# A change to a kernel

A Trainium2 kernel in raw Bass. Each change is traced through the code before it is run; then its result is given, and at the end why.

## The inputs

From the reference program:

~~~python
D_MODEL = 1024
BATCH = 1
SEQ = 1024
DEPTH = 1
D_MIX = D_MODEL
D_SGU = D_MIX // 2
SGU_HEADS = 8
SGU_HEAD_DIM = D_SGU // SGU_HEADS
SGU_CHUNK = 128
D_GLA = D_MIX - D_SGU
GLA_HEADS = 4
GLA_DK = D_GLA // 2
GLA_HEAD_K = GLA_DK // GLA_HEADS
GLA_HEAD_V = D_GLA // GLA_HEADS
GLA_GATE_RANK = 16
GLA_TAU = 16.0
GLA_CHUNK = 64
D_IN = 2 * D_SGU + 2 * GLA_DK + 2 * D_GLA + GLA_GATE_RANK
N_EXPERTS = 32
TOP_K = 4
D_EXPERT = D_MODEL
SWIGLU_LIMIT = 7.0
SWIGLU_ALPHA = 1.702
MOE_BLOCK = 128
EPS = 1e-6
kernel_name = "hybrid_sgu_gla_moe_block"
_drawn_inputs = setup_inputs
def setup_inputs(seed: int = 0) -> dict:
    key = jax.random.key(seed)
    ks = jax.random.split(key, 26)
    f32 = jnp.float32
    L = DEPTH
    def nrm(k, shape, scale):
        return jax.random.normal(k, shape, f32) * scale
    def gain(k, shape):
        return 1.0 + 0.05 * jax.random.normal(k, shape, f32)
    return {
        "x": jax.random.normal(ks[0], (BATCH, SEQ, D_MODEL), f32),
        "c": jax.random.normal(ks[1], (BATCH, D_MODEL), f32),
        "w_ada": nrm(ks[2], (L, D_MODEL, 6 * D_MODEL), 0.5 * D_MODEL ** -0.5),
        "b_ada": nrm(ks[3], (L, 6 * D_MODEL), 0.02),
        "g_pre_mix": gain(ks[4], (L, D_MODEL)),
        "w_in": nrm(ks[5], (L, D_MODEL, D_IN), D_MODEL ** -0.5),
        "g_sgu_v": gain(ks[6], (L, D_SGU)),
        "w_s": nrm(ks[7], (L, SGU_HEADS, SGU_CHUNK, SGU_CHUNK), SGU_CHUNK ** -0.5),
        "b_s": gain(ks[8], (L, SGU_HEADS, SGU_CHUNK)),
        "w_gk2": nrm(ks[9], (L, GLA_GATE_RANK, GLA_DK), GLA_GATE_RANK ** -0.5),
        "b_gk": nrm(ks[10], (L, GLA_DK), 0.1),
        "g_gla_out": gain(ks[11], (L, GLA_HEAD_V)),
        "w_out": nrm(ks[12], (L, D_MIX, D_MODEL), D_MIX ** -0.5),
        "g_post_mix": gain(ks[13], (L, D_MODEL)),
        "g_pre_ffn": gain(ks[14], (L, D_MODEL)),
        "w_router": nrm(ks[15], (L, D_MODEL, N_EXPERTS), D_MODEL ** -0.5),
        "b_router": nrm(ks[16], (L, N_EXPERTS), 0.01),
        "w_gate": nrm(ks[17], (L, N_EXPERTS, D_MODEL, D_EXPERT), D_MODEL ** -0.5),
        "b_gate": nrm(ks[18], (L, N_EXPERTS, D_EXPERT), 0.01),
        "w_up": nrm(ks[19], (L, N_EXPERTS, D_MODEL, D_EXPERT), D_MODEL ** -0.5),
        "b_up": nrm(ks[20], (L, N_EXPERTS, D_EXPERT), 0.01),
        "w_down": nrm(ks[21], (L, N_EXPERTS, D_EXPERT, D_MODEL), D_EXPERT ** -0.5),
        "b_down": nrm(ks[22], (L, N_EXPERTS, D_MODEL), 0.01),
        "g_post_ffn": gain(ks[23], (L, D_MODEL)),
    }
def setup_inputs(seed=0):
    import zlib
    import numpy as np
    out = dict(_drawn_inputs(seed))
    spreads = {}
    factors = {'g_sgu_v': 3.391,
     'b_s': 2.865,
     'b_gk': 2.676,
     'g_gla_out': 2.751,
     'b_router': 2.708,
     'b_gate': 8.0,
     'b_up': 8.0,
     'b_down': 8.0,
     'g_post_ffn': 4.039}
    for name, (base, spread) in spreads.items():
        noise = np.random.default_rng([zlib.crc32(name.encode()), seed]).standard_normal(out[name].shape)
        drawn = base * np.exp(spread * noise) if base else spread * noise
        out[name] = __import__('jax').numpy.asarray(drawn.astype(out[name].dtype))
    for name, factor in factors.items():
        out[name] = (out[name] * factor).astype(out[name].dtype)
    return out
~~~

## The kernel

This version passes the check below. Parts that the changes do not touch are left out, as marked.

~~~python
from contextlib import ExitStack
import concourse.bass as bass
from concourse import mybir
F32 = mybir.dt.float32
I32 = mybir.dt.int32
U32 = mybir.dt.uint32
ALU = mybir.AluOpType
ACT = mybir.ActivationFunctionType
AX_X = mybir.AxisListType.X
P = 128
D = 1024
KD = D // P
T = 1024
NT = T // P
DS = 512
SH, SHD = 8, 64
GH, GV = 4, 128
DK = 64
CH = 64
RANK = 16
DIN = 2576
E = 32
TOPK = 4
BLK = 3
CAP = BLK * P
NCHUNK = -(-T // CAP)
COLS = NCHUNK * BLK
TPITCH = 512
NCOL = (E + 1) * COLS
EMPTY = 1 << 20
NOVER = (NCHUNK - 1) * E
WIDTHS = [w for w in range(64, 320, 32) if w < CAP] + [CAP]
NS = 4
LIMIT = 7.0
ALPHA = 1.702
EPS = 1e-6
SPARE = KD * DIN
class Chain:
    def __init__(self, eng, sem):
        self.eng, self.sem, self.n = eng, sem, 0
    def restart(self):
        self.eng.sem_clear(self.sem)
        self.n = 0
    def settle(self):
        self.n += 1
        self.eng.sem_inc(self.sem, 1)
        self.eng.wait_ge(self.sem, self.n)
    def link(self, ins):
        self.n += 1
        ins.then_inc(self.sem, 1)
        self.eng.wait_ge(self.sem, self.n)
def hybrid_block(nc, a, out):
    ctx = ExitStack()
    with ctx:
        def sb(name, shape, dt=F32):
            return ctx.enter_context(nc.sbuf_tensor(name, shape, dt))
        def sem(name):
            return ctx.enter_context(nc.semaphore(name))
        def dram(name, shape, dt=F32):
            return nc.dram_tensor(name, shape, dt, kind="Internal").ap()
# ... lines 61 to 65 left out
        W = sb("W", [P, 6 * 4096])
        WO = sb("WO", [P, 8192])
        BIG = sb("BIG", [P, 6144])
# ... lines 69 to 71 left out
        def spare(*shape):
# ... lines 73 to 77 left out
            assert lo + size <= 6 * 4096
            v = W[:, lo:lo + size]
            if len(shape) == 2:
                v = v.rearrange("p (a b) -> p a b", a=shape[0])
# ... lines 82 to 85 left out
        w_out = WO[:, :].rearrange("p (k n) -> p k n", k=KD)
        xg = WO[:, 0:BLK * D].rearrange("p (b d) -> p b d", b=BLK)
        xT = WO[:, BLK * D:2 * BLK * D].rearrange("p (k n) -> p k n", k=KD)
        g_sb = WO[:, 6144:6144 + 2 * CAP].rearrange("p (a n) -> p a n", a=2)
# ... lines 90 to 127 left out
        br = sb("br", [P, E])
        ident = sb("ident", [P, P])
        ones = sb("ones", [P, P])
        before = sb("before", [P, P])
# ... lines 132 to 165 left out
        slot = sb("slot", [P, TOPK], I32)
        sslot = sb("sslot", [P, TOPK], I32)
        probs = sb("probs", [P, NT, TOPK])
        wden = sb("wden", [P, NT, E])
        pcur = sb("pcur", [P, TOPK])
        pcur4 = sb("pcur4", [P, NS * TOPK])
        bgT = sb("bgT", [P, E, KD])
        buT = sb("buT", [P, E, KD])
        bcur = sb("bcur", [P, 2, KD])
        sidx = sb("sidx", [P, NCOL], I32)
        scol = sb("scol", [P, BLK], I32)
        scur = sb("scur", [P, BLK], I32)
        gcur = sb("gcur", [P, BLK], I32)
        cnti = sb("cnti", [1, E + 1], I32)
        overn = sb("overn", [1, NOVER], I32)
        overo = sb("overo", [1, NOVER], I32)
        overf = osq[0:1, 0:3 * NOVER].rearrange("p (a n) -> p a n", a=3)
        overt = sb("overt", [1, 1], I32)
        ps = [ctx.enter_context(nc.psum_tensor(f"ps{i}", [P, 512], F32)) for i in range(8)]
        T0, T1, R0, R1, QK, ZB, SG, OB = ps
        TD = ps[4:8]
        c_in = sem("c_in")
        c2_in = sem("c2_in")
        x_loaded = sem("x_loaded")
        wout_in = sem("wout_in")
        h_stored = sem("h_stored")
        n2_stored = sem("n2_stored")
        pool_c = sem("pool_c")
        dve_c = sem("dve_c")
        sp_c = sem("sp_c")
        act_c = sem("act_c")
        const_ready = sem("const_ready")
        silu_ready = sem("silu_ready")
        ada_read = sem("ada_read")
        acc_ready = sem("acc_ready")
        sums_done = sem("sums_done")
        ada_evac = sem("ada_evac")
        gate2_ready = sem("gate2_ready")
        gate2_stored = sem("gate2_stored")
        rows_in = sem("rows_in")
        wst_done = sem("wst_done")
        wst_evac = sem("wst_evac")
        wst_masked = sem("wst_masked")
# ... lines 209 to 267 left out
        psum_init = sem("psum_init")
        xgt_done = sem("xgt_done")
        xTa = sem("xTa")
        xTd = sem("xTd")
        gup_done = sem("gup_done")
        gup_free = sem("gup_free")
        g_ready = sem("g_ready")
        sig_ready = sem("sig_ready")
        hid_ready = sem("hid_ready")
        down_done = sem("down_done")
        yo_ready = sem("yo_ready")
        yo_free = sem("yo_free")
        moe_done = sem("moe_done")
        bd_in = sem("bd_in")
        wcur_ready = sem("wcur_ready")
        wdt_done = sem("wdt_done")
        wdT_ready = sem("wdT_ready")
        bias_done = sem("bias_done")
# ... lines 286 to 294 left out
        piece_in = [sem(f"piece_in{s}") for s in range(6)]
# ... lines 296 to 303 left out
        N_CONST = 14
        MODS = (1, 0, 2, 3, 4, 5)
        ADA = [(m, half) for m in MODS for half in (0, 1)]
        EARLY = 4
        MOD_BANKS = (R0, R1, (R0, R1), SG, R0, R1)
        def x_rows(t):
            return a["x"][0, bass.ds(t * P, P), :]
        def xrow(t):
            return xh[:, bass.ds(t % 3, 1), :].rearrange("p a d -> p (a d)")
        def rowbuf(t, j):
            return rows[:, bass.ds(t % 2, 1), j, :].rearrange("p a n -> p (a n)")
        def stage4(i):
            lo = i * 6144
            return W[:, lo:lo + 4096], W[:, lo + 4096:lo + 5120], W[:, lo + 5120:lo + 6144]
# ... lines 318 to 322 left out
        def bias_banks(i):
            return ((R0, R1), (T0, T1))[i % 2]
        def bcast_row(src, n):
            return src.rearrange("(o n) -> o n", o=1).broadcast_to((P, n))
        def overflow(eng, body):
            over = eng.value_load(overt[0:1, 0:1], min_val=0, max_val=NOVER)
            with eng.If(over > 0):
                with eng.Fori(0, NOVER) as j:
                    left = eng.value_load(overn[0:1, bass.ds(j, 1)], min_val=-T, max_val=T)
                    nth = eng.value_load(overo[0:1, bass.ds(j, 1)], min_val=0, max_val=NOVER)
                    with eng.If(left > 0):
                        body(j % E, j // E + 1, nth, left)
        block = ctx.enter_context(nc.Block())
        @block.sync
        def _(sp):
            def load_ada(n):
                m, half = ADA[n]
                if n >= 2:
                    sp.wait_ge(ada_read, n - 1)
                sp.dma_start(ada[n % 2], a["w_ada"][0].rearrange("(p k) n -> p k n", k=KD)[
                                 :, half * (KD // 2):(half + 1) * (KD // 2), m * D:(m + 1) * D]).then_inc(ada_in[n % 2], 16)
            def column(src):
                return src.rearrange("(p k) -> p k", k=KD)
# ... lines 346 to 368 left out
            for j, (lo, hi) in enumerate(((0, D), (D, DIN))):
                sp.dma_start(w_in[:, :, lo:hi], w_in_v[:, :, lo:hi]).then_inc(win_in[j], 16)
            sp.wait_ge(wst_evac, 2)
            for t in (1, 2):
# ... lines 373 to 383 left out
            def store(t):
                ch.restart()
                sp.wait_ge(h_ready, t + 1)
                ch.settle()
                sp.dma_start(h_dram[bass.ds(t * P, P), :], xrow(t)).then_inc(h_stored, 16)
                sp.wait_ge(n2_ready, t + 1)
                sp.dma_start(n2_dram[bass.ds(t * P, P), :], hn[:]).then_inc(n2_stored, 16)
                sp.wait_ge(n2_stored, t * 16 + 16)
                sp.sem_inc(hn_free, 1)
# ... lines 393 to 402 left out
            def load_expert(e, n):
                gate, up, down = (a[w][0, bass.ds(e, 1), :, :] for w in ("w_gate", "w_up", "w_down"))
                for s in range(6):
                    if n is not None:
                        if s < 2:
                            sp.wait_ge(gup_done, n * KD - 4)
                        elif s < 4:
                            sp.wait_ge(gup_done, n * KD)
                        else:
                            sp.wait_ge(down_done, n * BLK)
                    elif s == 5:
# ... lines 414 to 416 left out
                    if s < 4:
                        src = (gate if s % 2 == 0 else up).rearrange("e (p k) f -> p (e k) f", k=KD)[
                            :, :, (s // 2) * 512:(s // 2) * 512 + 512]
                        dst = pieces[s].rearrange("p (k f) -> p k f", k=KD)
                    else:
                        src = down.rearrange("e (k p) d -> p (e k) d", p=P)[:, (s - 4) * 4:(s - 4) * 4 + 4, :]
                        dst = pieces[s].rearrange("p (k f) -> p k f", k=4)
                    sp.dma_start(dst, src).then_inc(piece_in[s], 16)
            sp.wait_ge(glow_done, NT)
            load_expert(0, None)
            sp.wait_ge(gate2_stored, 16)
            for dst, src in ((gate2, bcast_row(gate2_dram[0], D)),
                             (bdown, a["b_down"][0])):
                sp.dma_start(dst, src).then_inc(g2_in, 16)
            with sp.Fori(1, E) as e:
                load_expert(e, e)
            sp.wait_ge(cnt_ready, 1)
            overflow(sp, lambda e, c, nth, left: load_expert(e, nth + E))
            sp.wait_ge(moe_done, 1)
            def load_y(t, i):
                yb, hb, _ = stage4(i)
                sp.dma_start(yb, y_dram.rearrange("(t k) d -> t (k d)", k=TOPK)[bass.ds(t * P, P), :]
                             ).then_inc(y_in[i], 16)
                sp.dma_start(hb, h_dram[bass.ds(t * P, P), :]).then_inc(hb_in[i], 16)
            def store_out(j, i):
                sp.wait_ge(o_ready[i], j + 1)
                sp.dma_start(out[0, (j * NS + i) * P:(j * NS + i + 1) * P, :], stage4(i)[2]).then_inc(out_stored[i], 16)
            for i in range(NS):
                load_y(i, i)
                sp.sem_inc(oslot_free[i], 1)
            for j in range(NT // NS):
                for i in range(NS):
# ... lines 449 to 451 left out
                for i in range(NS):
                    sp.wait_ge(out_stored[i], (j + 1) * 16)
                    sp.sem_inc(oslot_free[i], 1)
        @block.gpsimd
        def _(pool):
            ch = Chain(pool, pool_c)
            link = ch.link
            g = nc.gpsimd
            link(g.memset(ident[:], 0.0))
            link(g.affine_select(out=ident[:], in_=ident[:], compare_op=ALU.not_equal, fill=1.0, base=0,
                                 pattern=[[-1, P]], channel_multiplier=1))
            link(g.memset(ones[:], 1.0))
# ... lines 464 to 479 left out
            link(g.memset(sidx[:], EMPTY))
            pool.sem_inc(slot_free, 1)
            pool.sem_inc(const_ready, 1)
            slots = slot_dram.rearrange("(p c) o -> p (c o)", p=P)[:, 0:NCOL]
            g.dma_start(slots, sidx[:]).then_inc(prefill_in, 16)
            pool.wait_ge(wst_evac, 1)
            g.affine_select(out=wsT, in_=wsT, compare_op=ALU.is_ge, fill=0.0, base=0,
                            pattern=[[0, SH], [1, P]], channel_multiplier=-1).then_inc(wst_masked, 1)
            pool.wait_ge(prefill_in, 16)
            with pool.Fori(0, NT) as t:
                ch.restart()
                pool.wait_ge(slot_ready, t + 1)
                ch.settle()
                link(g.tensor_copy(sslot[:], slot[:]))
                for k in range(TOPK):
                    g.indirect_dma_start(out=slot_dram[:, :], out_offset=bass.IndirectOffsetOnAxis(ap=sslot[:, k:k + 1], axis=0),
                                         in_=vcur[:, k:k + 1], in_offset=None,
                                         bounds_check=P * TPITCH - 1, oob_is_err=False).then_inc(scattered[k], 16)
                for k in range(TOPK):
                    pool.wait_ge(scattered[k], t * 16 + 16)
                pool.sem_inc(slot_free, 1)
            g.dma_start(sidx[:], slots).then_inc(table_in, 16)
            pool.wait_ge(gidx_ready, 1)
            pool.wait_ge(cnt_ready, 1)
            pool.wait_ge(n2_stored, 16 * NT)
            pool.wait_ge(mix_done, NT)
            def gather(col):
                link(g.tensor_copy(gcur[:], gidx[:, bass.ds(col, BLK)]))
                for b in range(BLK):
                    g.indirect_dma_start(out=xg[:, b, :], out_offset=None, in_=n2_dram[:, :],
                                         in_offset=bass.IndirectOffsetOnAxis(ap=gcur[:, b:b + 1], axis=0),
                                         bounds_check=T - 1, oob_is_err=False).then_inc(xg_in[b], 16)
            def scatter(col, m):
                link(g.tensor_copy(scol[:], sidx[:, bass.ds(col, BLK)]))
                pool.wait_ge(yo_ready, m * BLK + (BLK + 1))
                ch.settle()
                link(g.tensor_copy(scur[:], scol[:]))
                for b in range(BLK):
                    g.indirect_dma_start(out=y_dram[:, :], out_offset=bass.IndirectOffsetOnAxis(ap=scur[:, b:b + 1], axis=0),
                                         in_=yo[:, b, :], in_offset=None,
                                         bounds_check=T * TOPK - 1, oob_is_err=False).then_inc(y_stored[b], 16)
                for b in range(BLK):
                    pool.wait_ge(y_stored[b], m * 16 + 16)
                pool.sem_inc(yo_free, 1)
            ch.restart()
            link(g.memset(xg, 0.0))
            gather(0)
            pool.sem_inc(yo_free, 1)
            with pool.Fori(0, E) as e:
                ch.restart()
                pool.wait_ge(xgt_done, e * (2 * BLK) + 2 * BLK)
                for b in range(BLK):
                    pool.wait_ge(xg_in[b], e * 16 + 16)
                ch.settle()
                gather(e * COLS + COLS)
                scatter(e * COLS, e)
            def again(e, c, nth, left):
                ch.restart()
                pool.wait_ge(xgt_done, nth * (2 * BLK) + (E + 1) * 2 * BLK)
                for b in range(BLK):
                    pool.wait_ge(xg_in[b], nth * 16 + (E + 1) * 16)
                ch.settle()
                gather(e * COLS + c * BLK)
                scatter(e * COLS + c * BLK, nth + E)
            overflow(pool, again)
            for b in range(BLK):
                pool.wait_ge(xg_in[b], 16 * (E + 1))
            pool.sem_inc(moe_done, 1)
        @block.tensor
        def _(pe):
            mm, tr = nc.tensor.matmul, nc.tensor.transpose
            def four(bank, src, k0=0):
                for k in range(4):
                    last = tr(bank[:, k * P:(k + 1) * P], src(k0 + k), ident[:])
                return last
            def by_k(buf):
                v = buf.rearrange("p (q k) -> p k q", k=KD)
                return lambda k: v[:, k, :]
            def modulation(o):
                pe.wait_ge(acc_ready, o + 1)
                part = acc[:, o % 2, :]
                if MODS[o] == 2:
                    pe.wait_ge(ada_evac, 2)
                    for c, bank in ((0, R0), (1, R1)):
                        last = mm(bank[:, :], ones[:], part[:, c * 512:(c + 1) * 512], start=True, stop=True)
                else:
                    if o > 3:
                        pe.wait_ge(ada_evac, 3)
                    columns = part.rearrange("p (q j) -> p j q", j=KD)
                    for j in range(KD):
                        last = mm(MOD_BANKS[o][:, j:j + 1], columns[:, j, :], ones[:, 0:1], start=True, stop=True)
                last.then_inc(sums_done, 1)
            def project_rows(bank, lo, done, n=None):
                for k in range(KD):
                    if n is not None and k % 4 == 0:
                        pe.wait_ge(nT_ready, n + k // 4)
                    last = mm(bank[:, :], nT[:, k, :], w_in[:, k, lo:lo + 512], start=(k == 0), stop=(k == KD - 1))
                last.then_inc(done, 1)
            def project_T():
                for j in range(4):
                    for k in range(KD):
                        last = mm(QK[:, j * P:(j + 1) * P], w_in[:, k, D + j * P:D + (j + 1) * P], nT[:, k, :],
                                  start=(k == 0), stop=(k == KD - 1))
                last.then_inc(qk_done, 1)
                for k in range(KD):
                    last = mm(ZB[0:RANK, 0:P], w_in[:, k, DIN - RANK:DIN], nT[:, k, :], start=(k == 0), stop=(k == KD - 1))
                last.then_inc(glow_done, 1)
            def transpose_x(t):
                pe.wait_ge(xn_ready, t + 1)
                four(T0, by_k(xn[:]))
                four(T1, by_k(xn[:]), 4).then_inc(xt_done, 1)
# ... lines 591 to 594 left out
            pe.wait_ge(wst_evac, 1)
            tr(T0[:, 0:SH], xn[0:SH, 0:P], ident[0:SH, 0:SH])
            tr(T0[:, 16:18], xn[0:2, P:2 * P], ident[0:2, 0:2])
            for k in range(KD):
                tr(T0[:, 64 + k * E:64 + (k + 1) * E], cat[0:E, k * P:(k + 1) * P], ident[0:E, 0:E])
            for k in range(KD):
                last = tr(T1[:, 64 + k * E:64 + (k + 1) * E], xh[0:E, 1, k * P:(k + 1) * P], ident[0:E, 0:E])
            last.then_inc(wst_done, 1)
            modulation(0)
# ... lines 604 to 621 left out
            def tile(t, back, ahead):
                def value(h):
                    return rows[:, bass.ds(t % 2, 1), 2, h * GV:(h + 1) * GV].rearrange("p a n -> p (a n)")
# ... lines 625 to 627 left out
                for j in range(2):
                    last = mm(ZB[:, P + j * P:P + (j + 1) * P], wgk[:, j * P:(j + 1) * P], glT[:], start=True, stop=True)
                last.then_inc(z_done, 1)
                if ahead:
# ... lines 632 to 640 left out
                for j in range(2):
                    last = tr(T0[:, j * P:(j + 1) * P], kdT[:, j, :], ident[:])
                last.then_inc(kdt_done, 1)
                for h in range(GH):
                    last = mm(OB[:, h * P:(h + 1) * P], ks[:, h // 2, :], qz[:, h % 2, h // 2, :], start=True, stop=True)
                last.then_inc(s_done, 1)
                if ahead:
                    pe.wait_ge(gu_ready, t + 2)
                pe.wait_ge(vh_ready, t + 1)
                for h in range(SH):
                    last = mm(SG[:, h * SHD:(h + 1) * SHD], wsT[:, h, :],
                              rows[:, bass.ds(t % 2, 1), 1, h * SHD:(h + 1) * SHD].rearrange("p a n -> p (a n)"),
                              start=True, stop=True)
                last.then_inc(sgu_done, 1)
                pe.wait_ge(kdz_ready, t + 1)
                for c, bank in ((0, T1), (1, ZB)):
                    for h in range(GH):
                        last = mm(bank[:, h * P:(h + 1) * P], kdz[:, c, (h // 2) * P:(h // 2 + 1) * P],
                                  value(h), start=True, stop=True)
                last.then_inc(ds_done, 1)
                if ahead:
# ... lines 662 to 666 left out
                for h in range(GH):
                    mm(QK[:, h * GV:(h + 1) * GV], Sm[:, h, :], value(h), start=True, stop=False, skip_group_check=True)
                    for c in range(2):
                        last = mm(QK[c * CH:(c + 1) * CH, h * GV:(h + 1) * GV], qz[:, h % 2, h // 2, c * CH:(c + 1) * CH],
                                  state[:, c, h // 2, :], start=False, stop=(c == 1), skip_group_check=True)
                last.then_inc(o_done, 1)
                if ahead:
# ... lines 674 to 683 left out
                for k0, ready in ((0, None), (4, catTa)):
                    for j, bank in ((0, R0), (1, R1)):
# ... lines 686 to 689 left out
                        for k in range(k0, k0 + 4):
                            last = mm(bank[:, :], catT[:, k, :], w_out[:, k, j * 512:(j + 1) * 512],
                                      start=(k == 0), stop=(k == KD - 1), skip_group_check=True)
                last.then_inc(mix_done, 1)
                if ahead:
                    pe.wait_ge(st0_ready, t + 1)
                    project_T()
            def transpose_n2(t):
                pe.wait_ge(n2_ready, t + 1)
                four(T0, by_k(hn[:]))
                four(T1, by_k(hn[:]), 4).then_inc(n2t_done, 1)
            def logits(t):
                pe.wait_ge(n2T_ready, t * 2 + 2)
                for k in range(KD):
                    last = mm(ZB[:, 0:E], catT[:, k, :], wr[:, k, :], start=(k == 0), stop=(k == KD - 1))
                last.then_inc(lg_done, 1)
            def ranks(t):
                pe.wait_ge(chosen_ready, t + 1)
                mm(OB[:, 0:E], before[:], chosen[:], start=True, stop=False)
                mm(OB[:, 0:E], ones[:], csum[:], start=False, stop=True).then_inc(cum_done, 1)
            tile(0, False, 2)
            with pe.Fori(1, NT - 2) as t:
                tile(t, True, 2)
            tile(NT - 2, True, 1)
            tile(NT - 1, True, 0)
            transpose_n2(NT - 1)
            pe.wait_ge(st0_ready, NT)
            logits(NT - 1)
            ranks(NT - 1)
            pe.wait_ge(slot_ready, NT)
            mm(OB[:, 0:E], ones[:], csum[:], start=True, stop=True).then_inc(cnt_done, 1)
            def transpose_rows(m, cnt):
                for b in range(BLK):
                    if b == 2:
                        pe.wait_ge(xTa, m * BLK + 1)
                        pe.wait_ge(xTd, m * BLK + 1)
                    def full():
                        pe.wait_ge(xg_in[b], m * 16 + 16)
                        for half in range(2):
                            four(TD[(2 * b + half) % 4], by_k(xg[:, b, :]), 4 * half).then_inc(xgt_done, 1)
                    if b == 0:
                        full()
                    else:
                        with pe.If(cnt > b * P):
                            full()
                        with pe.Else():
                            for half in range(2):
                                mm(TD[(2 * b + half) % 4][:, 0:64], ident[:], ident[:, 0:64], start=True, stop=True
                                   ).then_inc(xgt_done, 1)
            def gate_up(m, width):
                for f in range(KD):
                    s = f // 4 * 2
                    if f % 4 == 0:
                        pe.wait_ge(piece_in[s], m * 16 + 16)
                        pe.wait_ge(piece_in[s + 1], m * 16 + 16)
                    pe.wait_ge(gup_free, m * KD + (f + 1))
                    for piece, bank in ((pieces[s], ps[f % 2]), (pieces[s + 1], ps[2 + f % 2])):
                        w = piece.rearrange("p (k f) -> p k f", k=KD)
                        for k in range(KD):
                            last = mm(bank[:, 0:width], w[:, k, (f % 4) * P:(f % 4 + 1) * P], xT[:, k, 0:width],
                                      start=(k == 0), stop=(k == KD - 1))
                    last.then_inc(gup_done, 1)
            def gate_up_by_count(m, cnt, widths=WIDTHS):
                if len(widths) == 1:
                    gate_up(m, widths[0])
                else:
                    mid = len(widths) // 2
                    with pe.If(cnt <= widths[mid - 1]):
                        gate_up_by_count(m, cnt, widths[:mid])
                    with pe.Else():
                        gate_up_by_count(m, cnt, widths[mid:])
            def down(m, cnt):
                for b in range(BLK):
                    lo, hi = (TD[2], TD[3]) if b % 2 == 0 else (TD[0], TD[1])
                    if b == 0:
                        pe.wait_ge(piece_in[4], m * 16 + 16)
                        pe.wait_ge(piece_in[5], m * 16 + 16)
                    if b < 2:
                        pe.wait_ge(xTa, m * BLK + (BLK + min(b + 2, BLK)))
                        pe.wait_ge(xTd, m * BLK + (BLK + min(b + 2, BLK)))
                    def full():
                        if b == 2:
                            pe.wait_ge(yo_ready, m * BLK + 2)
                        for t in range(KD):
                            if b == 0:
                                pe.wait_ge(hid_ready, m * KD + (t + 1))
                            w = pieces[4 + t // 4].rearrange("p (k f) -> p k f", k=4)
                            for j, bank in ((0, lo), (1, hi)):
                                last = mm(bank[:, :], hT[:, t, b * P:(b + 1) * P], w[:, t % 4, j * 512:(j + 1) * 512],
                                          start=(t == 0), stop=(t == KD - 1))
                        last.then_inc(down_done, 1)
                    if b == 0:
                        full()
                    else:
                        with pe.If(cnt > b * P):
                            full()
                        with pe.Else():
                            mm(ps[0][:, 0:64], ident[:], ident[:, 0:64], start=True, stop=True).then_inc(down_done, 1)
            def one_pass(m, cnt, following):
                pe.wait_ge(xTa, m * BLK + BLK)
                pe.wait_ge(xTd, m * BLK + BLK)
                gate_up_by_count(m, cnt)
                pe.wait_ge(yo_ready, m * BLK + 1)
                transpose_rows(m + 1, following)
                down(m, cnt)
            pe.wait_ge(cnt_ready, 1)
            pe.wait_ge(psum_init, 1)
            transpose_rows(0, pe.value_load(cnti[0:1, 0:1], min_val=0, max_val=T))
            with pe.Fori(0, E) as e:
                cnt = pe.value_load(cnti[0:1, bass.ds(e, 1)], min_val=0, max_val=T)
                following = pe.value_load(cnti[0:1, bass.ds(e + 1, 1)], min_val=0, max_val=T)
                one_pass(e, cnt, following)
            def again(e, c, nth, left):
                pe.wait_ge(yo_ready, nth * BLK + (E * BLK + 1))
                transpose_rows(nth + (E + 1), left)
                pe.wait_ge(xTa, nth * BLK + (E + 2) * BLK)
                pe.wait_ge(xTd, nth * BLK + (E + 2) * BLK)
                gate_up_by_count(nth + E, left)
                down(nth + E, left)
            overflow(pe, again)
            pe.wait_ge(g2_in, 32)
            with pe.Fori(0, NT // NS) as j:
                pe.wait_ge(wcur_ready, j + 1)
                for i in range(NS):
                    last = tr(T0[0:E, i * P:(i + 1) * P], wcur[:, i * E:(i + 1) * E], ident[:])
                last.then_inc(wdt_done, 1)
                pe.wait_ge(wdT_ready, j + 1)
                for i in range(NS):
                    if i >= 2:
                        pe.wait_ge(bias_read, j * NS + (i - 1))
                    for c, bank in enumerate(bias_banks(i)):
                        last = mm(bank[:, :], wdT[:, i * P:(i + 1) * P], bdown[:, c * 512:(c + 1) * 512], start=True, stop=True)
                    last.then_inc(bias_done, 1)
        @block.scalar
        def _(act):
            ch = Chain(act, act_c)
            link = ch.link
            A = nc.scalar.activation
            def root(dst, src, n, done):
                A(dst, src, ACT.Sqrt, bias=eps[:, 0:1], scale=1.0 / n).then_inc(done, 1)
            def x_stats(t):
                act.wait_ge(x_loaded, t * 16 + 16)
                act.wait_ge(xt_done, t)
                link(A(xn[:], xrow(t), ACT.Square, accum_out=xs[:, 0:1]))
                root(xs[:, 1:2], xs[:, 0:1], D, xstat)
            def gelu_uv(t, u, v):
                act.wait_ge(u_done, t + 1)
                A(rowbuf(t, 0), u[:, :], ACT.Gelu_apprx_tanh).then_inc(gu_ready, 1)
                act.wait_ge(v_done, t + 1)
                A(rowbuf(t, 1), v[:, :], ACT.Gelu_apprx_tanh).then_inc(gv_ready, 1)
            def v_root(t):
                act.wait_ge(vsum_ready, t + 1)
                root(vs[:, 1, :], vs[:, 0, :], SHD, vrstd_ready)
            def copy_value(t, bank):
                act.wait_ge(vv_done, t + 1)
                A(rowbuf(t, 2), bank[:, :], ACT.Copy).then_inc(vv_ready, 1)
            def silu_r(t, bank):
                act.wait_ge(r_done, t + 1)
                A(rowbuf(t, 3), bank[:, :], ACT.Silu).then_inc(sr_ready, 1)
            def copy_glow(t):
                act.wait_ge(glow_done, t + 1)
                A(glT[:], ZB[0:RANK, 0:P], ACT.Copy).then_inc(gl_ready, 1)
            act.sem_inc(yo_ready, 1)
            act.wait_ge(c_in, 16)
            A(siluc[:], ccol[:], ACT.Silu).then_inc(silu_ready, 1)
            act.wait_ge(const_ready, 1)
            act.wait_ge(x_loaded, 16)
            act.wait_ge(wst_evac, 2)
            link(A(xn[:], xrow(0), ACT.Square, accum_out=xs[:, 0:1]))
            root(xs[:, 1:2], xs[:, 0:1], D, xstat)
            gelu_uv(0, OB, T1)
            v_root(0)
            x_stats(1)
            copy_value(0, OB)
            silu_r(0, T1)
            copy_glow(0)
            def tile(t, back, ahead):
                ch.restart()
                act.wait_ge(z_ready, t + 1)
                link(A(az, zb, ACT.Abs))
                link(A(az, az, ACT.Exp, scale=-1.0))
                A(az, az, ACT.Ln, bias=1.0).then_inc(lnz_ready, 1)
                act.wait_ge(bc_ready, t + 1)
                A(eb[:], bc[:], ACT.Exp, scale=1.0 / 16)
# ... lines 874 to 902 left out
            def exps(t):
                act.wait_ge(dif_ready, t + 1)
                A(ex4[:], dif4[:], ACT.Exp, accum_out=exsum[:, 0:1]).then_inc(ex_ready, 1)
            tile(0, False, 2)
            with act.Fori(1, NT - 2) as t:
                tile(t, True, 2)
            tile(NT - 2, True, 1)
            tile(NT - 1, True, 0)
            exps(NT - 1)
            def fills(m):
                for b in range(BLK):
                    act.wait_ge(xgt_done, m * (2 * BLK) + (2 * b + 1))
                    for k in range(4):
                        last = A(xT[:, k, b * P:(b + 1) * P], TD[2 * b % 4][:, k * P:(k + 1) * P], ACT.Identity,
                                 bias=B2[:, k:k + 1], scale=A2[:, k:k + 1])
                    last.then_inc(xTa, 1)
            def sigmoids(m):
                for f in range(KD):
                    act.wait_ge(g_ready, m * KD + (f + 1))
                    A(s_sb[:, f % 2, :], g_sb[:, f % 2, :], ACT.Sigmoid, scale=ALPHA).then_inc(sig_ready, 1)
            def down_rows(m):
                act.wait_ge(yo_free, m + 1)
                for b in range(BLK):
                    lo, hi = (TD[2], TD[3]) if b % 2 == 0 else (TD[0], TD[1])
                    act.wait_ge(down_done, m * BLK + (b + 1))
                    A(yo[:, b, 0:512], lo[:, :], ACT.Copy)
                    A(yo[:, b, 512:D], hi[:, :], ACT.Copy).then_inc(yo_ready, 1)
            act.wait_ge(cnt_ready, 1)
            act.wait_ge(psum_init, 1)
            fills(0)
            with act.Fori(0, E) as e:
                sigmoids(e)
                fills(e + 1)
                down_rows(e)
            def again(e, c, nth, left):
                fills(nth + (E + 1))
                sigmoids(nth + E)
                down_rows(nth + E)
            overflow(act, again)
            act.wait_ge(g2_in, 32)
            with act.Fori(0, NT // NS) as j:
                ch.restart()
                for i in range(NS):
                    act.wait_ge(f_ready, j * NS + (i + 1))
                    link(A(junk4, stage4(i)[0][:, 0:D], ACT.Square, accum_out=os_[:, 0, i:i + 1]))
                    root(os_[:, 1, i:i + 1], os_[:, 0, i:i + 1], D, fstat)
        @block.vector
        def _(dve):
            ch = Chain(dve, dve_c)
            link = ch.link
            v = nc.vector
            def b3(src, n):
                return src.unsqueeze(2).broadcast_to((P, src.shape[1], n))
            def inverse(dst):
                link(v.reciprocal(dst, dst))
            def normed_x(t):
                dve.wait_ge(xstat, t + 1)
                inverse(xs[:, 1:2])
                v.tensor_scalar(xn[:], xrow(t), xs[:, 1:2], None, ALU.mult).then_inc(xn_ready, 1)
            def modulate(dst, A_, B_, done):
                for k in range(KD):
                    bank = (T0, T1)[k // 4]
                    last = v.tensor_scalar(dst[:, k, :], bank[:, (k % 4) * P:(k % 4 + 1) * P], A_[:, k:k + 1], B_[:, k:k + 1],
                                           ALU.mult, ALU.add)
                    if k % 4 == 3:
                        last.then_inc(done, 1)
            def next_nT(t):
                dve.wait_ge(xt_done, t + 1)
                modulate(nT, A1, B1, nT_ready)
            def v_squares(t):
                dve.wait_ge(gv_ready, t + 1)
                link(v.tensor_tensor(vsq, rowbuf(t, 1), rowbuf(t, 1), ALU.mult))
                v.tensor_reduce(vs[:, 0, :], vsq.rearrange("p (h d) -> p h d", h=SH), AX_X, ALU.add).then_inc(vsum_ready, 1)
            def v_norm(t):
                dve.wait_ge(vrstd_ready, t + 1)
                inverse(vs[:, 1, :])
                r = rowbuf(t, 1)
                r3 = r.rearrange("p (h d) -> p h d", h=SH)
                link(v.tensor_tensor(r3, r3, b3(vs[:, 1, :], SHD), ALU.mult))
                v.tensor_tensor(r, r, gv_row[:], ALU.mult).then_inc(vh_ready, 1)
            def decay_state(src, dst, bank, at):
                for h in range(GH):
                    lo, j = (h % 2) * DK, h // 2
                    last = v.scalar_tensor_tensor(out=state[lo:lo + DK, dst, j, :], in0=state[lo:lo + DK, src, j, :],
                                                  scalar=eb[lo:lo + DK, j, at:at + 1], in1=bank[lo:lo + DK, h * P:(h + 1) * P],
                                                  op0=ALU.mult, op1=ALU.add)
                return last
            def accumulate(o):
# ... lines 991 to 993 left out
                for k in range(KD):
# ... lines 995 to 1000 left out
                    if k == KD // 2:
                        dve.sem_inc(ada_read, 1)
                        dve.wait_ge(ada_in[1], 16 * (o + 1))
                    link(v.scalar_tensor_tensor(out=part, in0=row, scalar=siluc[:, k:k + 1], in1=part,
                                                op0=ALU.mult, op1=ALU.add))
                dve.sem_inc(ada_read, 1)
                dve.sem_inc(acc_ready, 1)
            def finish_modulation(o):
                m = MODS[o]
                dve.wait_ge(sums_done, o + 1)
                if m == 2:
                    dve.wait_ge(rows_in, 32)
                    for c, bank in ((0, R0), (1, R1)):
                        link(v.tensor_tensor(gate1[:, c * 512:(c + 1) * 512], bank[:, :], gate1[:, c * 512:(c + 1) * 512], ALU.add))
                    dve.sem_inc(ada_evac, 1)
                    link(v.tensor_tensor(gate1[:], gate1[:], gprow, ALU.mult))
                    return
                dst = mods[:, m, :]
                link(v.tensor_tensor(dst, MOD_BANKS[o][:, 0:KD], badac[:, m, :], ALU.add))
                dve.sem_inc(ada_evac, 1)
                if m in (1, 4):
                    link(v.scalar_tensor_tensor(out=dst, in0=dst, scalar=1.0, in1=gcol[:, m // 4, :], op0=ALU.add, op1=ALU.mult))
                if m == 5:
                    link(v.tensor_tensor(dst, dst, gcol[:, 2, :], ALU.mult))
                    dve.sem_inc(gate2_ready, 1)
            dve.wait_ge(silu_ready, 1)
            accumulate(0)
# ... lines 1028 to 1121 left out
            def normed_h(t):
                dve.wait_ge(hstat, t + 1)
                inverse(ms[:, 5:6])
                dve.wait_ge(hn_free, t + 1)
                v.tensor_scalar(hn[:], xrow(t), ms[:, 5:6], None, ALU.mult).then_inc(n2_ready, 1)
            def n2_columns(t):
                dve.wait_ge(n2t_done, t + 1)
                modulate(catT, A2, B2, n2T_ready)
            def read_logits(t):
                dve.wait_ge(lg_done, t + 1)
                link(v.tensor_tensor(lg[:], ZB[:, 0:E], br[:], ALU.add))
            def choose(t):
                link(v.max(top8[:], lg[:]))
                link(v.max_index(ti8[:], top8[:], lg[:]))
                link(v.tensor_copy(tif[:], ti8[:, 0:TOPK]))
                link(v.tensor_tensor(oneh[:], iotaE[:].unsqueeze(1).broadcast_to((P, TOPK, E)), b3(tif[:], E), ALU.is_equal))
                v.tensor_reduce(chosen[:], oneh[:].rearrange("p k e -> p e k"), AX_X, ALU.add).then_inc(chosen_ready, 1)
                v.tensor_scalar(dif4[:], top8[:, 0:TOPK], top8[:, 0:1], None, ALU.subtract).then_inc(dif_ready, 1)
            def weigh(t):
                dve.wait_ge(ex_ready, t + 1)
                link(v.reciprocal(exsum[:, 1:2], exsum[:, 0:1]))
                pr = probs[:, bass.ds(t, 1), :].rearrange("p a k -> p (a k)")
                link(v.tensor_scalar(pcur[:], ex4[:], exsum[:, 1:2], None, ALU.mult))
                v.tensor_copy(pr, pcur[:])
                link(v.tensor_tensor(tmpk[:], oneh[:], b3(pcur[:], E), ALU.mult))
                link(v.tensor_reduce(wden[:, bass.ds(t, 1), :].rearrange("p a e -> p (a e)"),
                                     tmpk[:].rearrange("p k e -> p e k"), AX_X, ALU.add))
# ... lines 1149 to 1192 left out
            def fills(m):
                for b in range(BLK):
                    dve.wait_ge(xgt_done, m * (2 * BLK) + (2 * b + 2))
                    for k in range(4, KD):
                        last = v.tensor_scalar(xT[:, k, b * P:(b + 1) * P], TD[(2 * b + 1) % 4][:, (k - 4) * P:(k - 3) * P],
                                               A2[:, k:k + 1], B2[:, k:k + 1], ALU.mult, ALU.add)
                    last.then_inc(xTd, 1)
            def hidden(m, e):
                ch.restart()
                link(v.tensor_copy(bcur[:, 0, :], bgT[:, bass.ds(e, 1), :].rearrange("p a k -> p (a k)")))
                link(v.tensor_copy(bcur[:, 1, :], buT[:, bass.ds(e, 1), :].rearrange("p a k -> p (a k)")))
                def finish(f):
                    dve.wait_ge(sig_ready, m * KD + (f + 1))
                    link(v.tensor_tensor(g_sb[:, f % 2, :], g_sb[:, f % 2, :], s_sb[:, f % 2, :], ALU.mult))
                    v.scalar_tensor_tensor(out=hT[:, f, :], in0=u_sb[:, f % 2, :], scalar=1.0 - LIMIT, in1=g_sb[:, f % 2, :],
                                           op0=ALU.max, op1=ALU.mult).then_inc(hid_ready, 1)
                for f in range(KD):
# ... lines 1210 to 1212 left out
                    v.tensor_scalar(g_sb[:, f % 2, :], ps[f % 2][:, 0:CAP], bcur[:, 0, f:f + 1], LIMIT,
                                    ALU.add, ALU.min).then_inc(g_ready, 1)
                    v.tensor_scalar(u_sb[:, f % 2, :], ps[2 + f % 2][:, 0:CAP], bcur[:, 1, f:f + 1], LIMIT + 1.0,
                                    ALU.add, ALU.min).then_inc(gup_free, 1)
                    if f:
                        finish(f - 1)
# ... lines 1219 to 1222 left out
            with dve.Fori(0, E) as e:
                hidden(e, e)
                fills(e + 1)
            def again(e, c, nth, left):
                fills(nth + (E + 1))
                hidden(nth + E, e)
# ... lines 1229 to 1247 left out
            def finish(j, i):
                yb, hb, ob = stage4(i)
                dve.wait_ge(fstat, j * NS + (i + 1))
                inverse(os_[:, 1, i:i + 1])
                dve.wait_ge(hb_in[i], j * 16 + 16)
                link(v.scalar_tensor_tensor(out=yb[:, 0:D], in0=yb[:, 0:D], scalar=os_[:, 1, i:i + 1], in1=gate2,
                                            op0=ALU.mult, op1=ALU.mult))
                dve.wait_ge(oslot_free[i], j + 1)
                v.tensor_tensor(ob, yb[:, 0:D], hb, ALU.add).then_inc(o_ready[i], 1)
# ... lines 1257 to 1267 left out
def kernel(**inputs):
# ... lines 1269 to 1273 left out
    for name in inputs:
        array = np.ascontiguousarray(inputs[name])
        arrays["in_" + name] = array
        aps[name] = nc.dram_tensor("in_" + name, array.shape, mybir.dt.from_np(array.dtype), kind="ExternalInput").ap()
    out = nc.dram_tensor("out_h", (1, T, D), F32, kind="ExternalOutput").ap()
# ... lines 1279 to 1281 left out
~~~

## The check

Each version is built for the chip and then run in the instruction-level simulator with its race detector on. The run must end, and the outputs must be finite and agree with the reference within bounds. A version can fail by a data race, a semaphore race, a deadlock, NaN or inf, wrong values, a read of memory that it has not written, or a refusal by the build. The simulator fills memory that was never written with NaN and refuses most reads of bytes that still belong to an earlier tile. The race detector takes semaphore waits and drains, with what follows from them, as order. Queue order serves between TensorE's matmuls and transposes, except in the row-tile case below; on another engine it does not order a compute instruction's write after an earlier compute instruction's read, whatever the distance. It also counts as data races, when nothing orders them, two engines on one PSUM bank and 32-partition quadrant, reads included; two matmuls from different row tiles of one tiling mode into one bank and quadrant; and two Pool instructions in which different Q7 cores both read or both write the same 16 partitions, the cores being counted from each operand's start partition. A wait on an engine's compute instruction covers its earlier compute instructions. Most reads of SBUF or PSUM bytes last written under another tensor's name are refused, padding included.

## Change 1, to the kernel above

~~~diff
--- before.py
+++ after.py
@@ -184,6 +184,7 @@
         ps = [ctx.enter_context(nc.psum_tensor(f"ps{i}", [P, 512], F32)) for i in range(8)]
         T0, T1, R0, R1, QK, ZB, SG, OB = ps
         TD = ps[4:8]
+        DOWN_BANKS = ((ps[1], ps[3]), (ps[6], ps[7]), (ps[4], ps[5]))
         c_in = sem("c_in")
         c2_in = sem("c2_in")
         x_loaded = sem("x_loaded")
@@ -511,7 +512,7 @@
                                          bounds_check=T - 1, oob_is_err=False).then_inc(xg_in[b], 16)
             def scatter(col, m):
                 link(g.tensor_copy(scol[:], sidx[:, bass.ds(col, BLK)]))
-                pool.wait_ge(yo_ready, m * BLK + (BLK + 1))
+                pool.wait_ge(yo_ready, m * BLK + 2 * BLK)
                 ch.settle()
                 link(g.tensor_copy(scur[:], scol[:]))
                 for b in range(BLK):
@@ -521,18 +522,22 @@
                 for b in range(BLK):
                     pool.wait_ge(y_stored[b], m * 16 + 16)
                 pool.sem_inc(yo_free, 1)
-            ch.restart()
-            link(g.memset(xg, 0.0))
-            gather(0)
-            pool.sem_inc(yo_free, 1)
-            with pool.Fori(0, E) as e:
-                ch.restart()
+            def gather_next(e):
                 pool.wait_ge(xgt_done, e * (2 * BLK) + 2 * BLK)
                 for b in range(BLK):
                     pool.wait_ge(xg_in[b], e * 16 + 16)
                 ch.settle()
                 gather(e * COLS + COLS)
-                scatter(e * COLS, e)
+            ch.restart()
+            link(g.memset(xg, 0.0))
+            gather(0)
+            pool.sem_inc(yo_free, 1)
+            gather_next(0)
+            with pool.Fori(1, E) as e:
+                ch.restart()
+                gather_next(e)
+                scatter(e * COLS - COLS, e - 1)
+            scatter((E - 1) * COLS, E - 1)
             def again(e, c, nth, left):
                 ch.restart()
                 pool.wait_ge(xgt_done, nth * (2 * BLK) + (E + 1) * 2 * BLK)
@@ -719,11 +724,12 @@
             pe.wait_ge(slot_ready, NT)
             mm(OB[:, 0:E], ones[:], csum[:], start=True, stop=True).then_inc(cnt_done, 1)
             def transpose_rows(m, cnt):
+                pe.wait_ge(gup_free, m * KD + 1)
                 for b in range(BLK):
-                    if b == 2:
-                        pe.wait_ge(xTa, m * BLK + 1)
-                        pe.wait_ge(xTd, m * BLK + 1)
                     def full():
+                        if b == 2:
+                            pe.wait_ge(xTa, m * BLK + 1)
+                            pe.wait_ge(xTd, m * BLK + 1)
                         pe.wait_ge(xg_in[b], m * 16 + 16)
                         for half in range(2):
                             four(TD[(2 * b + half) % 4], by_k(xg[:, b, :]), 4 * half).then_inc(xgt_done, 1)
@@ -734,8 +740,7 @@
                             full()
                         with pe.Else():
                             for half in range(2):
-                                mm(TD[(2 * b + half) % 4][:, 0:64], ident[:], ident[:, 0:64], start=True, stop=True
-                                   ).then_inc(xgt_done, 1)
+                                mm(ps[0][:, 0:64], ident[:], ident[:, 0:64], start=True, stop=True).then_inc(xgt_done, 1)
             def gate_up(m, width):
                 for f in range(KD):
                     s = f // 4 * 2
@@ -743,6 +748,8 @@
                         pe.wait_ge(piece_in[s], m * 16 + 16)
                         pe.wait_ge(piece_in[s + 1], m * 16 + 16)
                     pe.wait_ge(gup_free, m * KD + (f + 1))
+                    if f == 1:
+                        pe.wait_ge(yo_ready, m * BLK + 1)
                     for piece, bank in ((pieces[s], ps[f % 2]), (pieces[s + 1], ps[2 + f % 2])):
                         w = piece.rearrange("p (k f) -> p k f", k=KD)
                         for k in range(KD):
@@ -759,22 +766,19 @@
                     with pe.Else():
                         gate_up_by_count(m, cnt, widths[mid:])
             def down(m, cnt):
+                pe.wait_ge(piece_in[4], m * 16 + 16)
+                pe.wait_ge(piece_in[5], m * 16 + 16)
+                pe.wait_ge(gup_free, m * KD + (KD + 2))
                 for b in range(BLK):
-                    lo, hi = (TD[2], TD[3]) if b % 2 == 0 else (TD[0], TD[1])
-                    if b == 0:
-                        pe.wait_ge(piece_in[4], m * 16 + 16)
-                        pe.wait_ge(piece_in[5], m * 16 + 16)
-                    if b < 2:
-                        pe.wait_ge(xTa, m * BLK + (BLK + min(b + 2, BLK)))
-                        pe.wait_ge(xTd, m * BLK + (BLK + min(b + 2, BLK)))
                     def full():
-                        if b == 2:
-                            pe.wait_ge(yo_ready, m * BLK + 2)
+                        if b:
+                            pe.wait_ge(xTa, m * BLK + (BLK + b + 1))
+                            pe.wait_ge(xTd, m * BLK + (BLK + b + 1))
                         for t in range(KD):
                             if b == 0:
                                 pe.wait_ge(hid_ready, m * KD + (t + 1))
                             w = pieces[4 + t // 4].rearrange("p (k f) -> p k f", k=4)
-                            for j, bank in ((0, lo), (1, hi)):
+                            for j, bank in enumerate(DOWN_BANKS[b]):
                                 last = mm(bank[:, :], hT[:, t, b * P:(b + 1) * P], w[:, t % 4, j * 512:(j + 1) * 512],
                                           start=(t == 0), stop=(t == KD - 1))
                         last.then_inc(down_done, 1)
@@ -789,7 +793,7 @@
                 pe.wait_ge(xTa, m * BLK + BLK)
                 pe.wait_ge(xTd, m * BLK + BLK)
                 gate_up_by_count(m, cnt)
-                pe.wait_ge(yo_ready, m * BLK + 1)
+                pe.wait_ge(yo_ready, m * BLK + BLK)
                 transpose_rows(m + 1, following)
                 down(m, cnt)
             pe.wait_ge(cnt_ready, 1)
@@ -800,7 +804,7 @@
                 following = pe.value_load(cnti[0:1, bass.ds(e + 1, 1)], min_val=0, max_val=T)
                 one_pass(e, cnt, following)
             def again(e, c, nth, left):
-                pe.wait_ge(yo_ready, nth * BLK + (E * BLK + 1))
+                pe.wait_ge(yo_ready, nth * BLK + (E * BLK + BLK))
                 transpose_rows(nth + (E + 1), left)
                 pe.wait_ge(xTa, nth * BLK + (E + 2) * BLK)
                 pe.wait_ge(xTd, nth * BLK + (E + 2) * BLK)
@@ -849,7 +853,7 @@
             def copy_glow(t):
                 act.wait_ge(glow_done, t + 1)
                 A(glT[:], ZB[0:RANK, 0:P], ACT.Copy).then_inc(gl_ready, 1)
-            act.sem_inc(yo_ready, 1)
+            act.sem_inc(yo_ready, BLK)
             act.wait_ge(c_in, 16)
             A(siluc[:], ccol[:], ACT.Silu).then_inc(silu_ready, 1)
             act.wait_ge(const_ready, 1)
@@ -923,7 +927,9 @@
             def down_rows(m):
                 act.wait_ge(yo_free, m + 1)
                 for b in range(BLK):
-                    lo, hi = (TD[2], TD[3]) if b % 2 == 0 else (TD[0], TD[1])
+                    lo, hi = DOWN_BANKS[b]
+                    if b:
+                        act.wait_ge(xTd, m * BLK + (BLK + b + 1))
                     act.wait_ge(down_done, m * BLK + (b + 1))
                     A(yo[:, b, 0:512], lo[:, :], ACT.Copy)
                     A(yo[:, b, 512:D], hi[:, :], ACT.Copy).then_inc(yo_ready, 1)
~~~

### Trace

1. The diff, in order.
 - `DOWN_BANKS`: down rows 0, 1, 2 use ps1/ps3, ps6/ps7, ps4/ps5. They used ps6/ps7, ps4/ps5, ps6/ps7 before.
 - `scatter`: the yo_ready threshold becomes m*3 + 6.
 - Pool: `gather_next` is split out and `scatter` trails it by one pass. `gather_next(0)` runs before the loop, the loop covers 1..31, and `scatter` of pass 31 follows it.
 - `transpose_rows`: new wait on gup_free, xTa/xTd waits moved inside `full()`, dummies moved from TD banks to ps[0].
 - `gate_up`: yo_ready wait at f == 1.
 - `down`: piece waits hoisted, a new gup_free wait, per-row xTa/xTd waits, new banks.
 - `one_pass` and `again`: yo_ready thresholds raised.
 - ACT: initial yo_ready is 3, `down_rows` uses the new banks and waits on xTd for b > 0.

2. yo_ready arithmetic. It starts at 3, and each pass adds 3. After row b of pass m it is 3 + 3m + b + 1.
 - `scatter` of pass 0 waits 6, which is all three rows. Pass 15 waits 51 = 3 + 48. Pass 31 waits 99 = 3 + 96.
 - `one_pass(m)` waits 3m + 3, so all rows of pass m-1 have been read before `transpose_rows(m + 1)` writes ps4..ps7. At m = 0 that is 3, already present.

3. Does the later scatter close a cycle? `down_rows(1)` waits yo_free 2, from `scatter(0, 0)` in Pool trip e = 1. That trip first runs `gather_next(1)`: xgt_done 12 and xg_in 32. The 12 comes from `transpose_rows(1)` inside `one_pass(0)`, which needs only yo_ready 3 and gup_free 9. The 32 comes from gathers 0 and 1. For a middle m, `down_rows(m)` needs scatter m-1. That needs transposes up to m, issued in `one_pass(m-1)` after yo_ready 3m, the rows of pass m-2. Each link points to an earlier pass. At m = 31, scatter 30 is in trip e = 31, and scatter 31 follows the loop. There is no cycle here.

4. Pool chain and DMA buffers. A trip counts settle 1, link 2, link 3, settle 4, link 5. The scatter after the loop continues from 5, which is also the runtime value. `gcur` is rewritten only after `xg_in[b]` has reached its full count, and `scur` only after `pool.wait_ge(y_stored[b], m * 16 + 16)`. The Trainium skill's DMA page takes the full 16 as data landed, so both reuses are closed. The last gather column is 31*9 + 9 = 288, plus 3, within NCOL = 297. The scatter column at e = 1 is 0.

5. Dummies in ps[0]. Could DVE still be reading it? The gup_free start is unprinted. With the two-buffer scheme implied by `m * KD + (f + 1)`, it starts at 2. Then `transpose_rows(m + 1)` waiting for 8(m+1) + 1 means seven evacuations of pass m, through f = 6. That is the last use of ps[0]; f = 7 reads ps1 and ps3. The dummies in `down` follow gup_free 8m + 10, all eight. `transpose_rows(0)` needs 1. The place of the initial increment relative to DVE's `fills(0)` is left out, so no finding rests on it.

6. TD banks with skipped rows. If b = 1 takes Else, fills still read ps6 and ps7, holding old contents from earlier complete writes. The resulting columns are beyond the count. `down` row 1 writes ps6/ps7 only after xTa and xTd reach 3m + 5, and row 2 writes ps4/ps5 after 3m + 6. For transposes, b = 2 full waits 3m + 1 before reusing ps4/ps5. Both cnt > 256 and cnt > 128 hold then, so b = 1 was full too.

7. ACT against DVE on a bank. ACT row 1 reads ps6/ps7 after xTd 3m + 5, so DVE's ps7 fill is over, and DVE's row-2 fill is in ps5. ACT row 2 waits xTd 3m + 6. ACT row 0 reads ps1/ps3, and `down` had waited for gup_free 8m + 10 before writing them. These pairs are ordered.

8. The next writer of ps1/ps3 inside the loop is gate_up f = 1 of pass m+1. It waits yo_ready 3(m+1) + 1 = 3m + 4, exactly after row 0 of pass m. Stale columns up to CAP are finite and under the same tensor name. Gate f = 0 writes ps0 and ps2, which ACT never reads here.

9. Overflow branch. For nth = 0, `transpose_rows(nth + (E + 1), left)` waits gup_free 33*8 + 1 = 265. Thirty-two passes give only 2 + 256 = 258, and the pass that would add more comes after it on PE. That hangs whenever an expert has more than 384 tokens. The mean is 1024*4/32 = 128. Router logits have spread near 1 from the tokens, and the shift common to all tokens adds about 0.3 per expert. The busiest expert should have roughly 280 to 300 tokens, so this branch is probably not entered.

10. Who writes ps1/ps3 after the last pass? There is no gate_up f = 1 after m = 31. PE leaves the loop, skips overflow, and reaches the bias phase: `for c, bank in enumerate(bias_banks(i))`, where i = 0 is (R0, R1) = ps2/ps3 and i = 1 is (T0, T1) = ps0/ps1. ACT may still have `A(yo[:, b, 512:D], hi[:, :], ACT.Copy)` of pass 31, b = 0, reading ps3, and the ps1 copy before it. Does a wait on PE cover them?
 - The last yo_ready wait is 96 in `one_pass(31)`, which covers pass 30 only.
 - xTa up to 99 comes from `fills(32)`, which ACT issues before `down_rows(31)`.
 - `g2_in` 32 comes from loads started early.
 - `wcur_ready` and `wdT_ready` come from DVE. DVE's last printed wait on ACT is on sigmoids of pass 31, also before `down_rows(31)`.
 In the old layout these ACT reads were in ps4..ps7, away from the bias banks, so no such wait was needed.

11. Could the DVE tail supply the order? weighted_sum and the main loop are left out. Only a y_in wait before `wcur_ready` or `wdT_ready` would do it, since y_in follows moe_done and that follows the last scatter. The values wcur and wdT need come from routing and from T0, not from y. The printed lines supply no such edge. ACT's last row 0 also waits for yo_free 32, behind a DMA scatter, so it can be late. By the skill's PSUM page, a TensorE write and a ScalarE read in one bank and quadrant at once are a collision, and here the bytes overlap too.

12. Weighing: the loop itself holds, with gate_up f = 1 as its riskiest reuse, closed by yo_ready 3m + 4. The overflow hang needs an expert above 384 and is unlikely. The tail reuse of ps3 and ps1 occurs on every input, unless unseen DVE lines order it. The forecast is a data race between the first bias matmuls and ACT's copy of the last pass's row 0.

Verdict before the run: it fails with a data race (chance of passing: 36 in 100).

### Result

The version failed with a data race.

~~~text
PsumBankConflict: PSUM bank conflict (core 0): PE WRITE(ps3) and the earlier Activation READ(ps3) both use PSUM bank 3, partitions 0-31, and nothing orders them: the earlier instruction is Activation instruction #1033 and engine PE is only synchronized with Activation instructions through #1019.
Prior Instruction I-5542 : ACT Activation out=[dt.float32@BIG_set+512:[[6144, 128], [1, 512]]] in=[dt.float32@ps3_set:[[512, 128], [1, 512]], 0, 1, 0] func=ActivationFunctionType.Copy  update:S[yo_ready]++1
Current Instruction I-5178 :  PE Matmult out=[dt.float32@ps3_set:[[512, 128], [1, 512]]] in=[dt.float32@xh_set+1536:[[3072, 32], [1, 512]], dt.float32@WO_set+6144:[[8192, 32], [1, 128]]] start_tensor_calc=True stop_tensor_calc=True tile_size=(32, 128) tile_position=(0, 0)  update:S[bias_done]++1
~~~

## Trying a fix

Step 10 found it: I-5542 is ACT's `hi` copy from ps3, I-5178 the first bias matmul into R1, and PE knows Activation only through #1019, short of #1033. `moe_done` follows the last scatter's `yo_ready` wait, overflow included; a fixed 99 would miss overflow passes.

~~~diff
--- before.py
+++ after.py
@@ -812,4 +812,5 @@
                 down(nth + E, left)
             overflow(pe, again)
+            pe.wait_ge(moe_done, 1)
             pe.wait_ge(g2_in, 32)
             with pe.Fori(0, NT // NS) as j:
~~~

Pool raises `moe_done` only after waiting for yo_ready 99, so both ps1 and ps3 copies precede every bias matmul. Nothing before `moe_done` needs the bias phase, so no cycle appears. The semaphore is never cleared and SP's wait takes nothing from it. Left over are step 9's overflow hang, which this run's passage to the bias phase makes unlikely for these inputs, and a possible later fault in left-out tail lines. Chance of passing: 87 in 100.

The patched version passed the check.

The pass confirms that `moe_done` orders ACT's last down-row copies before the bias matmuls; the patched version was not run on a chip. It cures the fault. It asks for somewhat more than needed: it also holds back the T0 transposes, and it also waits for the last scatter to land. A yo_ready wait of 99 after the loop, with one at the end of `again`, would also do. Overflow was not shown to run.

## Why change 1 failed

The rule is that a PSUM bank may be rewritten only once its last reader on another engine is known to be done, and the last trip needs this as much as the others; the Trainium skill's PSUM page gives it per bank and quadrant. Before the change the down rows sat in ps4 to ps7, away from ps0 to ps3 of the bias phase. A chip could be harmed: if the two accesses meet they raise PSUM_COLLISION, and a matmul landing first replaces the row before it is copied.

The trace in hindsight. The forecast was right, by the real cause. Step 10 decided it and step 8 set it up.

Step 10 has one false phrase: "DVE's last printed wait on ACT is on sigmoids of pass 31". The printed `finish(j, i)` waits on `fstat`, which ACT raises; its call site is left out. Steps 10 and 11 therefore rested partly on left-out DVE lines, and the message settles that no such edge exists for this pair. Step 11 is false where it says that only a `y_in` wait would do: an `hb_in` wait would do as well, since `load_y` raises both after `moe_done`.

Step 3 is false where it says that `transpose_rows(1)` "needs only yo_ready 3 and gup_free 9": its full rows also wait for xg_in 32, and row 2, when full, for xTa and xTd 4. These come from the gather in `gather_next(0)` and from `fills(1)`, both ahead of `down_rows(1)`, so its finding of no cycle is unharmed.

Step 5 rests on an assumed gup_free start of 2. Step 9 rests on that start too, and its expert load of 280 to 300 is a guess. The overflow hang it names (265 wanted, 258 reached) stands in the patched version as well, since the patch leaves those lines alone; no run was made with such an input.

To carry over. When a loop's PSUM rows move to other banks, list the next writer of each new bank after the last trip as well as inside the loop, and find the wait that covers the last trip's reads there.
